# A change to a kernel

A Trainium2 kernel in raw Bass for eight cores. Each change is traced through the code before it is run; then its result is given, and at the end why.

## The inputs

From the reference program:

~~~python
D_MODEL = 1024
BATCH = 1
SEQ = 2048
DEPTH = 2
DEC_BATCH = 8
DEC_SEQ = 8
PAST_LEN = 8192
PAGE_SIZE = 128
SB_HEADS = 8
SB_HEAD_DIM = 64
SB_WIDTH = SB_HEADS * SB_HEAD_DIM
SB_BLOCK = 128
SB_BIAS_INIT = -6.0
GDN_HEADS = 4
GDN_DK = 128
GDN_DV = 128
GDN_QK_WIDTH = GDN_HEADS * GDN_DK
GDN_V_WIDTH = GDN_HEADS * GDN_DV
GDN_QKV_WIDTH = 2 * GDN_QK_WIDTH + GDN_V_WIDTH
GDN_CONV = 4
GDN_CHUNK = 64
SC_WIDTH = D_MODEL
SC_CONV = 3
AB_IN_COLS = 4 * SB_WIDTH + GDN_QKV_WIDTH + GDN_V_WIDTH + 2 * GDN_HEADS
AB_MIX_WIDTH = SB_WIDTH + GDN_V_WIDTH
L_AB = (DEPTH + 1) // 2
L_C = DEPTH // 2
NORM_EPS = 1e-6
kernel_name = "stickbreak_gdn_shortconv_hybrid_step"
_drawn_inputs = setup_inputs
def setup_inputs(seed: int = 0) -> dict:
    key = jax.random.key(seed)
    ks = jax.random.split(key, 24)
    f32 = jnp.float32
    n_pages = PAST_LEN // PAGE_SIZE
    n_used = DEC_BATCH * n_pages
    n_pool = n_used + max(1, n_used // 4)
    page_table = jax.random.permutation(ks[0], n_pool)[:n_used].reshape(DEC_BATCH, n_pages).astype(jnp.int32)
    dt = jnp.exp(jax.random.uniform(ks[1], (L_AB, GDN_HEADS), f32, np.log(1e-3), np.log(1e-1)))
    return {
        "x_prompt": jax.random.normal(ks[2], (BATCH, SEQ, D_MODEL), f32),
        "x_sample": jax.random.normal(ks[3], (DEC_BATCH, DEC_SEQ, D_MODEL), f32),
        "cache_sb_k": jax.random.normal(ks[4], (L_AB, n_pool, PAGE_SIZE, SB_HEADS, SB_HEAD_DIM), f32),
        "cache_sb_v": jax.random.normal(ks[5], (L_AB, n_pool, PAGE_SIZE, SB_HEADS, SB_HEAD_DIM), f32),
        "state_gdn": jax.random.normal(ks[6], (L_AB, DEC_BATCH, GDN_HEADS, GDN_DK, GDN_DV), f32) * GDN_DK ** -0.5,
        "state_gdn_conv": jax.random.normal(ks[7], (L_AB, DEC_BATCH, GDN_CONV - 1, GDN_QKV_WIDTH), f32),
        "state_sconv": jax.random.normal(ks[8], (L_C, DEC_BATCH, SC_CONV - 1, SC_WIDTH), f32),
        "page_table": page_table,
        "norm_w": 1.0 + 0.02 * jax.random.normal(ks[9], (DEPTH, D_MODEL), f32),
        "ab_w_in": jax.random.normal(ks[10], (L_AB, D_MODEL, AB_IN_COLS), f32) * D_MODEL ** -0.5,
        "ab_sb_bias": SB_BIAS_INIT + 0.5 * jax.random.normal(ks[19], (L_AB, SB_HEADS), f32),
        "ab_conv_w": jax.random.normal(ks[11], (L_AB, GDN_CONV, GDN_QKV_WIDTH), f32) * GDN_CONV ** -0.5,
        "ab_a_log": jnp.log(jax.random.uniform(ks[12], (L_AB, GDN_HEADS), f32, 1.0, 16.0)),
        "ab_dt_bias": dt + jnp.log(-jnp.expm1(-dt)),
        "ab_out_norm_w": 1.0 + 0.02 * jax.random.normal(ks[13], (L_AB, GDN_DV), f32),
        "ab_w_out": jax.random.normal(ks[14], (L_AB, AB_MIX_WIDTH, D_MODEL), f32) * AB_MIX_WIDTH ** -0.5,
        "sc_w_in": jax.random.normal(ks[15], (L_C, D_MODEL, 4 * SC_WIDTH), f32) * D_MODEL ** -0.5,
        "sc_conv_w": jax.random.normal(ks[16], (L_C, SC_CONV, SC_WIDTH), f32) * SC_CONV ** -0.5,
        "sc_w_out": jax.random.normal(ks[17], (L_C, SC_WIDTH, D_MODEL), f32) * SC_WIDTH ** -0.5,
        "final_norm_w": 1.0 + 0.02 * jax.random.normal(ks[18], (D_MODEL,), f32),
    }
def setup_inputs(seed=0):
    import zlib
    import numpy as np
    out = dict(_drawn_inputs(seed))
    spreads = {}
    factors = {'ab_sb_bias': 36.608,
     'ab_out_norm_w': 5.01,
     'final_norm_w': 8.407,
     'cache_sb_k': 8.0,
     'cache_sb_v': 8.0}
    for name, (base, spread) in spreads.items():
        noise = np.random.default_rng([zlib.crc32(name.encode()), seed]).standard_normal(out[name].shape)
        drawn = base * np.exp(spread * noise) if base else spread * noise
        out[name] = jnp.asarray(drawn.astype(out[name].dtype))
    for name, factor in factors.items():
        out[name] = (out[name] * factor).astype(out[name].dtype)
    return out
~~~

## The kernel

This version passes the check below. Parts that the changes do not touch are left out, as marked.

~~~python
from contextlib import ExitStack
import numpy as np
import concourse.bass as bass
from concourse import mybir
F32 = mybir.dt.float32
F32R = mybir.dt.float32r
I32 = mybir.dt.int32
ACT = mybir.ActivationFunctionType
ALU = mybir.AluOpType
P = 128
D = 1024
KC = D // P
NCORE = 8
SEQ = 2048
OWN = SEQ // NCORE
TS = 8
# ... lines 17 to 19 left out
WQ = OWN + HALO
# ... lines 21 to 30 left out
GW = 412
# ... lines 32 to 54 left out
def rows_and_split(nc, name, src, w_dram, w_rows_dram, xh, xl, rstd, raw, dst, stored, next_w):
    NX, NB, NRAW = 2, 4, 4
    H = VB // 2
    NG = SEQ // P
    groups = [slice(n * P, (n + 1) * P) for n in range(NG - 1)] + [slice((NG - 1) * P, T)]
    widths = [g.stop - g.start for g in groups]
    W = widths[-1]
    chunks = [(j * P, 0) for j in range(NG)] + [(T - P, P - TS)]
    NJ = len(chunks)
    batches = [range(0, 4), range(4, 8), range(8, 12), range(12, 15), range(15, 16)]
    batch_of = [b for b, r in enumerate(batches) for _ in r]
    with Stage(nc, name) as st:
        x = st.sb("x", [P, NX, KC, W])
        sq = st.sb("sq", [P, KC, W])
        total = st.sb("total", [P, 2, W])
        w = st.sb("w", [P, KC])
        mean, eps = st.sb("mean", [P, P]), st.sb("eps", [P, 1])
        factor = st.sb("factor", [P, NJ])
        raw_more = st.sb("raw_more", [P, VB])
        hi, lo = (st.sb(s, [P, KC, VB], F32R) for s in ("hi", "lo"))
        out = st.sb("out", [P, 2, VB])
        ss, st_ = st.psum("ss", [P, 2, 512]), st.psum("st", [P, 2, 512])
        acc = st.psum("acc", [P, NB, 512])
        w_in, const_set = st.sem("w_in"), st.sem("const_set")
        x_in = [st.sem(f"x_in{b}") for b in range(NX)]
        raw_in = [st.sem(f"raw_in{b}") for b in range(NRAW)]
        w_rounded, reduced = st.sem("w_rounded"), st.sem("reduced")
        w_split = [st.sem(f"w_split_{s}") for s in ("dve", "pool")]
        squared, row_summed, row_logs, row_set = (st.sem(s) for s in ("squared", "row_summed", "row_logs", "row_set"))
        summed, logged, factor_set = st.sem("summed"), st.sem("logged"), st.sem("factor_set")
        rounded, split_off = st.sem("rounded"), st.sem("split_off")
        product, act_out, dve_out = st.sem("product"), st.sem("act_out"), st.sem("dve_out")
        block = st.block()
        is_split = lambda c: (w_split[c % 2], c // 2 + 1)
        raws = [raw[:, n * VB:(n + 1) * VB] for n in range(NRAW - 1)] + [raw_more[:]]
        @block.sync
        def _(sp):
            def load_x(n):
                if n >= NX:
                    sp.wait_ge(split_off, (n - NX + 1) * KC)
                    sp.wait_ge(squared, n - NX + 1)
                sp.dma_start(x[:, n % NX, :, 0:widths[n]], by_chunk(src)[:, :, groups[n]]).then_inc(x_in[n % NX], 16)
            def load_weights(c):
                if c >= NRAW:
                    sp.wait_ge(*is_split(c - NRAW))
                sp.dma_start(raws[c % NRAW], w_rows_dram[:, c]).then_inc(raw_in[c % NRAW], 16)
            load_x(0)
            sp.dma_start(w[:], w_dram).then_inc(w_in, 16)
            for c in range(4):
                load_weights(c)
# ... lines 105 to 113 stand in the diff
                    for n in range(2):
                        next_w.load(sp, n)
                t0, skip = chunks[j]
                sp.wait_ge(act_out, j + 1)
                sp.wait_ge(dve_out, j + 1)
                sp.dma_start(dst[t0 + skip:t0 + P], out[skip:, j % 2]).then_inc(stored[j % 2], 16)
            for b in range(2):
                sp.wait_ge(stored[b], 16 * ((NJ + 1 - b) // 2))
        def subtract_weights(eng, c):
            eng.wait_ge(w_rounded, c + 1)
            eng.tensor_tensor(lo[:, c], raws[c % NRAW], hi[:, c].bitcast(F32), ALU.subtract).then_inc(w_split[c % 2], 1)
        @block.gpsimd
        def _(pool):
            def reduce(n):
                pool.wait_ge(squared, n + 1)
                if n >= 2:
                    pool.wait_ge(summed, n - 1)
                for half in (4, 2):
                    pool.tensor_tensor(sq[:, 0:half, 0:widths[n]], sq[:, 0:half, 0:widths[n]],
                                       sq[:, half:2 * half, 0:widths[n]], ALU.add)
                    pool.drain()
                pool.tensor_tensor(total[:, n % 2, 0:widths[n]], sq[:, 0, 0:widths[n]], sq[:, 1, 0:widths[n]], ALU.add
                                   ).then_inc(reduced, 1)
            subtract_weights(pool, 1)
            subtract_weights(pool, 3)
            reduce(0)
            subtract_weights(pool, 5)
            subtract_weights(pool, 7)
            for n in range(1, NG):
                reduce(n)
        def out_ready(eng, j, half):
            eng.wait_ge(product, j * 2 + half + 1)
            if j >= 2:
                eng.wait_ge(stored[j % 2], j // 2 * 16)
            return out[:, j % 2, half * H:(half + 1) * H], acc[:, (j * 2 + half) % NB, 0:H]
        @block.scalar
        def _(act):
            nc.scalar.preload_act_table_set("natural_log_exp_and_others")
            act.wait_ge(const_set, 2)
            def square(n):
                if n >= 1:
                    act.wait_ge(reduced, n)
                nc.scalar.activation(sq[:, :, 0:widths[n]], x[:, n % NX, :, 0:widths[n]], ACT.Square).then_inc(squared, 1)
# ... lines 157 to 159 left out
            def round_x(n):
                act.wait_ge(x_in[n % NX], n // NX * 16 + 16)
                for c in range(KC):
                    nc.scalar.activation(xh[:, c, groups[n]], x[:, n % NX, c, 0:widths[n]], ACT.Copy, scale=w[:, c:c + 1]
                                         ).then_inc(rounded, 1)
            def factors(j):
                act.wait_ge(summed, min(j, NG - 1) + 1)
# ... lines 167 to 169 left out
                nc.scalar.activation(f, f, ACT.Exp, scale=-0.5).then_inc(factor_set, 1)
            def row(b):
                r = rstd[:, groups[batches[b][0]].start:groups[batches[b][-1]].stop]
                act.wait_ge(row_summed, batches[b][-1] + 1)
                nc.scalar.activation(r, ss[:, b % 2, 0:r.shape[-1]], ACT.Ln, bias=eps[:, 0:1]).then_inc(row_logs, 1)
                act.wait_ge(row_logs, b + 1)
                nc.scalar.activation(r, r, ACT.Exp, scale=-0.5).then_inc(row_set, 1)
# ... lines 177 to 187 left out
            for j in range(NJ):
                if j + 2 < NG:
# ... lines 190 to 194 left out
                nc.scalar.activation(o, i, ACT.Copy, scale=factor[:, j:j + 1]).then_inc(act_out, 1)
                if j < NG and j == batches[batch_of[j]][-1]:
                    row(batch_of[j])
                if j == NG - 4:
# ... lines 199 to 201 left out
        def _(pe):
            pe.wait_ge(const_set, 2)
            def sums(n):
                pe.wait_ge(reduced, n + 1)
                b = batch_of[n]
                at = groups[n].start - groups[batches[b][0]].start
                if b >= 2 and n == batches[b][0]:
                    pe.wait_ge(row_logs, b - 1)
                pe.matmul(ss[:, b % 2, at:at + widths[n]], mean[:], total[:, n % 2, 0:widths[n]], start=True, stop=True,
                          skip_group_check=True).then_inc(row_summed, 1)
                if n >= 2:
                    pe.wait_ge(logged, n - 1)
                mm = pe.matmul(st_[:, n % 2, 0:1], total[:, n % 2, 0:P], mean[:, 0:1], start=True, stop=True)
                if n == NG - 1:
                    pe.wait_ge(logged, n)
                    mm = pe.matmul(st_[:, (n + 1) % 2, 0:1], total[:, n % 2, TS:], mean[:, 0:1], start=True, stop=True)
                mm.then_inc(summed, 1)
            for j in range(NJ):
                toks = slice(chunks[j][0], chunks[j][0] + P)
                for half in range(2):
# ... lines 222 to 225 left out
                    for c in range(KC):
                        if half == 0:
                            pe.wait_ge(split_off, min(j * KC + c + 1, NG * KC))
# ... lines 229 to 234 left out
                if j < NG:
                    sums(j)
        @block.vector
        def _(dve):
            dve.memset(eps[:], EPS).then_inc(const_set, 1)
            dve.memset(mean[:], 1.0 / D).then_inc(const_set, 1)
            def subtract_x(n):
                for c in range(KC):
                    dve.wait_ge(rounded, n * KC + c + 1)
                    dve.scalar_tensor_tensor(xl[:, c, groups[n]], x[:, n % NX, c, 0:widths[n]], w[:, c:c + 1],
                                             xh[:, c, groups[n]].bitcast(F32), ALU.mult, ALU.subtract).then_inc(split_off, 1)
# ... lines 246 to 252 left out
            for j in range(NJ):
                if j + 2 < NG:
# ... lines 255 to 258 left out
                if j == NG - 4:
                    next_w.subtract(dve, 0)
def three_products(pe, out, w_hi, w_lo, x_hi, x_lo, x_split=None, order=range(KC)):
    for n, c in enumerate(order):
# ... lines 263 to 268 left out
class Weights:
# ... lines 270 to 290 left out
        if n >= self.splits:
            eng.wait_ge(*self.used(n - self.splits))
        copy = eng.copy if eng is self.nc.scalar else eng.tensor_copy
        copy(self.hi[n % self.splits], self.raw[n % self.raws]).then_inc(self.rounded, 1)
    def subtract(self, eng, n):
        eng.wait_ge(self.rounded, n + 1)
        eng.tensor_tensor(self.lo[n % self.splits], self.raw[n % self.raws],
                          self.hi[n % self.splits].bitcast(F32), ALU.subtract).then_inc(self.ready, 1)
    def product(self, pe, out, n, xh, xl, cols, x_split=None, order=range(KC)):
        b = n % self.splits
        return three_products(pe, out, lambda c: self.hi[b][:, c], lambda c: self.lo[b][:, c],
                              lambda c: xh[:, c, cols], lambda c: xl[:, c, cols], x_split, order)
def convolve(dve, parts, w, taps):
    for i in range(taps):
        for y, x in parts:
            v = x[:, i:i + y.shape[-1]]
            if i == 0:
                ins = dve.tensor_scalar(y, v, w[:, 0:1], None, ALU.mult)
            else:
                ins = dve.scalar_tensor_tensor(y, v, w[:, i:i + 1], y, ALU.mult, ALU.add)
        if i < taps - 1:
            dve.drain()
    return ins
GDN_PLAN = [x for h in range(GH) for x in ((h, OWN_WINDOW, P ** -0.5), (GH + h, CTX, 1.0), (2 * GH + h, CTX, None))]
def project(nc, name, blocks, par_dram, xh, xl, rstd, w, tail_dram, tail_stored):
    H = GDN_TAPS - 1
    NPAR = H + GDN_TAPS
    NBLK, NB, NS, AHEAD = len(blocks), 6, 4, 3
    wide = lambda n: len(blocks[n][1]) > 1
    kind = lambda n: blocks[n][2]
    conv = [n for n in range(NBLK) if kind(n) in ("qk", "v")]
    normed = [n for n in range(NBLK) if kind(n) == "qk"]
    silu = [n for n in range(NBLK) if kind(n) != "plain"]
    nth = lambda of, n: of.index(n) + 1
    same = lambda n: [m for m in range(NBLK) if wide(m) == wide(n)]
    items = [(n, g) for n, b in enumerate(blocks) for g in b[1]]
    first_item = [min(k for k, (m, _) in enumerate(items) if m == n) for n in range(NBLK)] + [len(items)]
    cols = [slice(b[1][0].start, b[1][-1].stop) for b in blocks]
# ... lines 329 to 334 stand in the diff
        for n in range(1, AHEAD):
            w.add_split(*(st.sb(f"{s}{n}", [P, KC, P], F32R)[:] for s in ("w_hi", "w_lo")))
        x = st.sb("x", [P, H + T])
        xs = st.sb("xs", [P, H + TS])
        y_wide, y_short = st.sb("y_wide", [P, 2, T]), st.sb("y_short", [P, NS, WIN])
        sq, root = st.sb("sq", [P, 2, GW]), st.sb("root", [P, 2, GW])
        par = st.sb("par", [P, len(conv), NPAR])
        tail = st.sb("tail", [P, len(conv), 2 * H])
        ones, eps = st.sb("ones", [P, P]), st.sb("eps", [P, 1])
        acc = st.psum("acc", [P, NB, 512])
        ss = st.psum("ss", [P, 2, 512])
        const_set, par_in = st.sem("const_set"), st.sem("par_in")
        convolved, activated = st.sem("convolved"), st.sem("activated")
        squared, summed, logs = st.sem("squared"), st.sem("summed"), st.sem("logs")
        root_set, scaled = st.sem("root_set"), st.sem("scaled")
        tail_out = st.sem("tail_out")
        wide_stored = [st.sem(f"wide_stored{b}") for b in range(2)]
        short_stored = [st.sem(f"short_stored{b}") for b in range(NS)]
        block = st.block()
        def buffer(n):
            at = same(n).index(n)
            b, of = (y_wide, wide_stored) if wide(n) else (y_short, short_stored)
            return b[:, at % len(of), 0:width[n]], of[at % len(of)], at // len(of) * 16
        @block.sync
        def _(sp):
            def store(n):
                y, stored, _ = buffer(n)
                sp.dma_start(blocks[n][3], y).then_inc(stored, 16)
            sp.dma_start(par[:], par_dram).then_inc(par_in, 16)
            for n in range(2, AHEAD):
                w.load(sp, n)
            for n in range(NBLK + 4):
                if n + AHEAD < NBLK:
                    w.load(sp, n + AHEAD)
                if 1 <= n <= NBLK:
                    if kind(n - 1) == "plain":
                        sp.wait_ge(copied, first_item[n])
                        store(n - 1)
                    elif kind(n - 1) != "qk":
                        sp.wait_ge(activated, nth(silu, n - 1))
                        store(n - 1)
                if n - 3 in normed:
                    sp.wait_ge(scaled, sums_before[n - 3] + len(blocks[n - 3][1]))
                    store(n - 3)
            sp.wait_ge(tail_out, len(conv))
            sp.dma_start(tail_dram, tail[:]).then_inc(tail_stored, 16)
            sp.wait_ge(tail_stored, 16)
            for n in range(NBLK):
                if n not in [m for m in range(NBLK) for l in same(m) if l > m and buffer(l)[1] is buffer(m)[1]]:
                    _, stored, before = buffer(n)
                    sp.wait_ge(stored, before + 16)
# ... lines 386 to 399 stand in the diff
                    if k >= NB:
# ... lines 401 to 408 stand in the diff
            def square(n, m):
                k, g = sums_before[n] + m, parts(n)[m]
                y, _, _ = buffer(n)
                if k >= 2:
# ... lines 413 to 418 stand in the diff
                    act.wait_ge(summed, k + 1)
                    if k >= 2:
                        act.wait_ge(scaled, k - 1)
                    nc.scalar.activation(r, ss[:, k % 2, 0:g.stop - g.start], ACT.Ln, bias=eps[:, 0:1]).then_inc(logs, 1)
                    if m + 2 < len(parts(n)):
                        square(n, m + 2)
                    act.wait_ge(logs, k + 1)
                    nc.scalar.activation(r, r, ACT.Exp, scale=-0.5).then_inc(root_set, 1)
            for n in range(1, AHEAD):
                w.round(act, n)
            for n in range(NBLK):
                if n + AHEAD < NBLK:
                    w.round(act, n + AHEAD)
                if n - 2 in normed:
                    roots(n - 2)
                if n in silu:
                    y, _, _ = buffer(n)
                    if n in conv:
                        act.wait_ge(convolved, nth(conv, n))
                    else:
                        act.wait_ge(copied, first_item[n + 1])
                    nc.scalar.activation(y, y, ACT.Silu).then_inc(activated, 1)
                if n in normed:
                    act.wait_ge(activated, nth(silu, n))
                    for m in range(min(2, len(parts(n)))):
                        square(n, m)
        @block.vector
        def _(dve):
            dve.memset(ones[:], 1.0).then_inc(const_set, 1)
            dve.memset(eps[:], EPS).then_inc(const_set, 1)
            dve.memset(x[:, 0:H], 0.0)
            for n in range(1, AHEAD):
                w.subtract(dve, n)
            dve.wait_ge(par_in, 16)
            def free(n):
                _, stored, before = buffer(n)
                if before:
                    dve.wait_ge(stored, before)
            def copy(n, k, to):
                g = items[k][1]
                at = g.start - cols[n].start
# ... lines 460 to 471 stand in the diff
                y, _, _ = buffer(n)
                if n not in conv:
# ... lines 474 to 479 stand in the diff
                    i = blocks[n][4]
                    prompt, taps = width[n] - TS, par[:, i, H:]
                    early = parts(n)[-1].start
# ... lines 483 to 488 stand in the diff
                        convolve(dve, [(y[:, 0:early], x[:, 0:H + early])], taps, GDN_TAPS)
                    copy(n, ks[-1], x[:, H:])
                    if n + AHEAD < NBLK:
                        w.subtract(dve, n + AHEAD)
                    dve.drain()
                    dve.tensor_copy(xs[:, H:], x[:, H + prompt:H + prompt + TS])
                    dve.drain()
                    dve.tensor_copy(tail[:, i, 0:H], x[:, prompt:prompt + H])
                    dve.tensor_copy(tail[:, i, H:], xs[:, TS:]).then_inc(tail_out, 1)
# ... lines 498 to 505 stand in the diff
        ident=k == q,
        suffix=-1.0 * (k >= q),
        suffix0=-1.0 * ((k >= q) | (k == 0)),
        earlier=k < q,
        not_earlier=-1e30 * (k >= q),
        upto=k <= q,
        later=-1e30 * (k > q),
        from_here=1e30 * (q >= k),
    )
    assert list(mats) == CONST
    return np.stack([m.astype(np.float32) for m in mats.values()], 1)
CONST = ["ident", "suffix", "suffix0", "earlier", "not_earlier", "upto", "later", "from_here"]
def join_halves():
    k, c = np.arange(P)[:, None], np.arange(P // 2)[None, :]
    return -1.0 * (k // 32 == 1 - c // 32).astype(np.float32)
def prompt_attention(nc, name, k_dram, vb_dram, win_dram, bias_dram, consts, held, const_dram, mix):
    NPAIR, KB = SBH // 2, P - 1
    NFULL = (SEQ - 1) // KB
    REST = SEQ - 1 - NFULL * KB
    NB = NFULL + 1
    PART = 4
    N = NPAIR * NB
    STEPS = [(i, b) for g in range(0, NPAIR, 2) for b in reversed(range(NB)) for i in (g, g + 1)]
    with Stage(nc, name) as st:
        q_raw, q = (st.sb(s, [P, NPAIR, WQ]) for s in ("q_raw", "q"))
        k = st.sb("k", [P, NPAIR, NB, P])
        v = st.sb("v", [P, NPAIR, NB, P])
        gate, o = (st.sb(s, [P, NPAIR, WQ]) for s in ("gate", "o"))
        bias, bias_lo, bias_pair = (st.sb(s, [P, SBH]) for s in ("bias", "bias_lo", "bias_pair"))
        bias_hi = st.sb("bias_hi", [P, SBH], F32R)
        bias_rows = st.sb("bias_rows", [P, NPAIR, WQ], F32R)
        ones = st.sb("ones", [P, WQ])
        is_key = st.sb("is_key", [P, P], F32R)
        ident, suffix, earlier, masked = (consts[s] for s in ("ident", "suffix0", "earlier", "not_earlier"))
        total = st.sb("total", [1, 2, 2, WQ])
        t, sp, a = (st.sb(s, [P, n, 2, WQ]) for s, n in (("t", 2), ("sp", 3), ("a", 3)))
        z = st.psum("z", [P, 3, 2, 512])
        out = st.psum("out", [P, 2, 512])
# ... lines 544 to 547 left out
        q_scaled, scores, exps, logs = (st.sem(s) for s in ("q_scaled", "scores", "exps", "logs"))
# ... lines 549 to 551 left out
        FIRST = NFULL - PART
        SPLIT = 113
        def where(s):
            i, b = STEPS[s]
            at = b * KB - WIN0
            c, d = max(0, at + 1) // 2 * 2, min(WQ, max(0, at + KB))
            return i, b, (P if b < NFULL else REST + 1), c, d, c - at + 1
        totals_by = lambda s: sum(b < NFULL for _, b in STEPS[:s])
        def load_keys(eng, i, late):
# ... lines 561 to 563 left out
            blocks = slice(FIRST, NFULL) if late else slice(0, FIRST)
            eng.dma_start(k[:, i, blocks, 1:], k_dram[rows, blocks.start * KB:blocks.stop * KB].rearrange("d (b k) -> d b k", k=KB)
                          ).then_inc(k_in[i][int(not late)], 16)
        def load_values(eng, i, late):
# ... lines 568 to 574 left out
            for at, to in ((1, SPLIT), (SPLIT, P)):
                eng.dma_start(v[at:to, i, 0], vb_dram[at - 1:to - 1, cols]).then_inc(v_in[i][1], 16)
# ... lines 577 to 663 left out
        def _(act):
# ... lines 665 to 667 left out
            nc.scalar.preload_act_table_set("natural_log_exp_and_others")
# ... lines 669 to 674 left out
            for s in range(N + 1):
                if s < N:
# ... lines 677 to 683 left out
                    nc.scalar.activation(t_s, t_s, ACT.Ln, bias=1.0).then_inc(logs, 1)
# ... lines 685 to 687 left out
        def _(dve):
            dve.memset(bias_rows[:].bitcast(F32), 0.0)
            dve.memset(is_key[:].bitcast(F32), 0.0)
            dve.memset(ones[:], 1.0)
# ... lines 692 to 694 left out
            for at in (0, SBD):
                r = slice(at, at + 2)
                dve.tensor_copy(bias_hi[r], bias[r])
                dve.tensor_copy(is_key[r, 1:], ones[r, 0:KB])
                dve.drain()
                dve.tensor_tensor(bias_lo[r], bias[r], bias_hi[r].bitcast(F32), ALU.subtract)
                dve.drain()
                dve.tensor_scalar(bias_lo[r], bias_lo[r], ident[r, at + 1:at + 2], None, ALU.mult)
                dve.drain()
                dve.scalar_tensor_tensor(bias_pair[r], bias_hi[r].bitcast(F32), ident[r, at:at + 1], bias_lo[r], ALU.mult, ALU.add)
                dve.drain()
                for i in range(NPAIR):
                    h = 2 * i + at // SBD
                    dve.tensor_scalar(bias_rows[r, i], ones[r], bias_pair[r, h:h + 1], None, ALU.mult)
            dve.drain()
            dve.sem_inc(const_set, 1)
            def scale(i):
                dve.wait_ge(q_in[i], 16)
                dve.tensor_scalar(q[:, i], q_raw[:, i], SBD ** -0.5, None, ALU.mult).then_inc(q_scaled, 1)
# ... lines 714 to 717 left out
            scale(0)
            scale(1)
            dve.wait_ge(zeros_set, 1)
            for s in range(N):
                i, b, rows, c, d, m = where(s)
                if s == NB:
                    scale(2)
                    scale(3)
# ... lines 726 to 734 left out
                dve.wait_ge(logs, s + 1)
# ... lines 736 to 757 left out
BLK = 32
PER = P // BLK
HALF = P // 2
def gdn_and_pages(nc, name, kv_dram, q_dram, vb_dram, win_dram, rate_dram, out_w_dram, consts, same_block_dram, state_dram,
# ... lines 762 to 766 left out
    ALL = NCH + 1
    FIRST_OUT = WIN0 // P
    GROUP = P // (H * PER)
    NGROUP = NCH // GROUP
# ... lines 771 to 775 left out
    before = lambda j, n=1: ORDER[ORDER.index(j) - n] if ORDER.index(j) >= n else None
    out_before = lambda j: outs[outs.index(j) - 1] if outs.index(j) else None
    NP = 4
# ... lines 779 to 783 left out
    W = NP * HQ
    HALF_Q, VH = HQ // 2, SBW // 2
# ... lines 786 to 788 left out
    for i, j in enumerate(ORDER):
# ... lines 790 to 805 left out
    for i, j in enumerate(ORDER):
# ... lines 807 to 816 left out
    def count(*steps):
        own = [x for x in STEPS if x[0] in steps]
        return {x: n + 1 for n, x in enumerate(own)}
# ... lines 820 to 822 left out
    at_pe = count("decay", "out_decay", "scores", "turn_k", "turn_v", "half32", "join32", "half64", "join64", "turn_out", *R)
    at_act = count("decay", "out_decay", "turn_k", "turn_v", "half64", "v_new0", "v_new1", "norm_out")
    at_dve = count("scores", "half32", "join32", "join64", "old0", "old1", "update0", "update1", "turn_out")
# ... lines 826 to 828 left out
    blocks, solved, solved_t = (nc.dram_tensor(f"{name}_{s}", (NGROUP * P, BLK * BLK), F32, kind="Internal").ap()
                                for s in ("blocks", "solved", "solved_t"))
# ... lines 831 to 838 left out
    with Stage(nc, name) as st:
# ... lines 840 to 848 left out
        ss, rstd = (st.sb(s, [P, H]) for s in ("ss", "rstd"))
        ones, eps = st.sb("ones", [P, P]), st.sb("eps", [P, 1])
# ... lines 851 to 883 left out
        L, M = ([st.psum(f"{s}{n}", [P, H, P]) for n in range(2)] for s in "LM")
# ... lines 885 to 898 left out
        squares, roots_log, roots = st.sem("squares"), st.sem("roots_log"), st.sem("roots")
# ... lines 900 to 904 left out
        new_scored, new_abs, new_exp, new_logs, new_plus, new_carried, new_weights, new_used = (
            st.sem(f"new_{s}") for s in ("scored", "abs", "exp", "logs", "plus", "carried", "weights", "used"))
        page_scored, biased, z_turned = st.sem("page_scored"), st.sem("biased"), st.sem("z_turned")
        absolute, shrunk, logs = st.sem("absolute"), st.sem("shrunk"), st.sem("logs")
        plus, summed, carried, weights, used = (st.sem(s) for s in ("plus", "summed", "carried", "weights", "used"))
# ... lines 910 to 923 left out
        def parts(t):
            return t.rearrange("p h (n s) -> p h n s", s=BLK)
        @block.sync
        def _(sp):
# ... lines 928 to 950 left out
            def store_blocks(j):
# ... lines 952 to 955 left out
                for d in range(PER):
                    at = slice(d * BLK, (d + 1) * BLK)
                    sp.dma_start(block_rows(blocks, j, d), m[at, j, :, block_columns(d)]).then_inc(block_stored[j // GROUP], 16)
            def load_blocks(n):
                sp.wait_ge(block_stored[n], 16 * GROUP * PER)
                sp.dma_start(blk[:, n].rearrange("p i c -> p (i c)"), blocks[n * P:(n + 1) * P]).then_inc(block_in[n], 16)
# ... lines 962 to 966 left out
            def load_y(j):
# ... lines 968 to 971 left out
                for d in range(PER):
                    at = slice(d * BLK, (d + 1) * BLK)
                    to = slice(d // 2 * BLK, (d // 2 + 1) * BLK)
                    if d % 2:
                        sp.dma_start(y2[at, b, :, to], block_rows(solved_t, j, d)).then_inc(y_in[b], 16)
                    else:
                        sp.dma_start(y[at, b, :, at], block_rows(solved_t, j, d)).then_inc(y_in[b], 16)
                        sp.dma_start(yt32[BLK - d // 2 * BLK:2 * BLK - d // 2 * BLK, b, :, at], block_rows(solved, j, d)).then_inc(y_in[b], 16)
# ... lines 980 to 1012 left out
            for i, j in enumerate(ORDER):
# ... lines 1014 to 1029 left out
        def _(pool):
            def gather(x):
# ... lines 1032 to 1036 left out
                for p in range(NP):
                    at = index[:, x * NP + p:x * NP + p + 1]
                    pool.indirect_dma_start(kvp[b][:, p], None, pool_dram, bass.IndirectOffsetOnAxis(ap=at, axis=0)
# ... lines 1040 to 1050 left out
            def solve_on(n):
                for c in left[:n]:
# ... lines 1053 to 1058 left out
                    ins = pool.tensor_tensor(inv[:, 0:c + 1, c + 1:BLK], inv[:, 0:c + 1, c + 1:BLK], t_, ALU.subtract)
# ... lines 1060 to 1075 left out
        def _(pe):
# ... lines 1077 to 1080 left out
            sums = lambda b: L[b][:].rearrange("p h c -> p (h c)")[:, 0:ALL * H]
            pe.matmul(sums(0), consts["upto"][:], g[:].rearrange("p j h -> p (j h)"), start=True, stop=True)
            pe.matmul(sums(1), ones[:], g[:].rearrange("p j h -> p (j h)"), start=True, stop=True).then_inc(gc_summed, 1)
# ... lines 1084 to 1099 left out
            def new_scores():
                pe.wait_ge(proj_in, 16 * 3)
                pe.wait_ge(ready, 1)
                pe.matmul(z[0:TS, 0:HQ], ones[0:1, 0:TS], bias_row[:].rearrange("a h q -> a (h q)"), start=True,
# ... lines 1104 to 1136 left out
            def page_carry(x):
                pe.wait_ge(plus, x + 1)
                pe.matmul(z, suffix[:], sp_[:], start=False, stop=True, skip_group_check=True)
                pe.wait_ge(summed, x + 1)
                pe.matmul(z, minus[:], acc[:], start=False, stop=True, skip_group_check=True).then_inc(carried, 1)
            def page_apply(x):
                pe.wait_ge(weights, x + 1)
                for p in range(NP):
                    for n in range(2):
                        at, of = (p % 2 * 2 + n) * HALF_Q, page_at(p).start + n * HALF_Q
                        mm = pe.matmul(O[at:at + HALF_Q], a[:, x % 2, of:of + HALF_Q], vp[x % NBUF][:, p, n * VH:(n + 1) * VH],
# ... lines 1148 to 1157 left out
            for step, j in STEPS:
# ... lines 1159 to 1177 left out
                last = before(j)
# ... lines 1179 to 1199 left out
                elif step == "turn_k":
                    if j == SAMPLE:
                        dve("scores", ORDER[-1])
                    else:
                        pe.wait_ge(kv_in[slot(j)], loads_of(j))
                        act("turn_v" if last == SAMPLE else "half64", last)
# ... lines 1206 to 1209 left out
                elif step == "half32":
                    pe.wait_ge(y_in[j % 3], (j // 3 + 1) * 16 * 6)
                    if j:
                        dve("join64", last)
# ... lines 1214 to 1232 left out
                elif step in ("old0", "old1"):
                    if last not in (None, SAMPLE):
                        dve(f"update{n}", last)
                    if last is not None and has_out(last):
                        act("norm_out", last)
                    mm = each(L[n][:, 0:2], keys(j)[:, half], its_state(j)[:, half])
                elif step in ("v_new0", "v_new1"):
# ... lines 1240 to 1244 left out
                    if last is not None and has_out(last):
                        dve("turn_out", last)
# ... lines 1247 to 1265 left out
        def _(act):
            act.dma_start(vn[:], vb_dram[SEQ:, 0:SBW]).then_inc(proj_in, 16)
            act.dma_start(bias[:], bias_dram).then_inc(bias_in, 16)
            for c in range(NC):
                for half in range(2):
                    at = c * 2 * C2 + half * C2
                    act.dma_start(bias_rows[at:at + C2], bias_rows_dram[c * C2:(c + 1) * C2]).then_inc(bias_in, 16)
            nc.scalar.preload_act_table_set("natural_log_exp_and_others")
# ... lines 1274 to 1276 left out
            nc.scalar.activation(beta[:], beta[:], ACT.Exp, scale=-1.0)
# ... lines 1278 to 1281 left out
            nc.scalar.activation(log_beta[:], log_beta[:], ACT.Exp, scale=-1.0)
            nc.scalar.activation(tmp[:], tmp[:], ACT.Exp, scale=-1.0).then_inc(log2, 1)
# ... lines 1284 to 1293 left out
            def new_logarithm():
# ... lines 1295 to 1298 left out
                nc.scalar.activation(new_t, new_t, ACT.Exp, scale=-1.0).then_inc(new_exp, 1)
# ... lines 1300 to 1311 left out
            def logarithm(x):
# ... lines 1313 to 1316 left out
                nc.scalar.activation(t[:], t[:], ACT.Exp, scale=-1.0).then_inc(shrunk, 1)
                act.wait_ge(shrunk, x + 1)
                nc.scalar.activation(t[:], t[:], ACT.Ln, bias=1.0).then_inc(logs, 1)
# ... lines 1320 to 1327 left out
            for step, j in STEPS:
# ... lines 1329 to 1342 left out
                b, back, last = two(j), before(j, 2), before(j)
                own, win = out_columns(j) if has_out(j) else (None, None)
                if step == "decay":
# ... lines 1346 to 1348 left out
                    for h in heads:
                        ins = nc.scalar.activation(dec[:, b, h], (X, L[0])[b][:, h], ACT.Exp, scale=-1.0,
# ... lines 1351 to 1358 left out
                elif step == "turn_k":
# ... lines 1360 to 1366 left out
                    for h in heads:
                        ins = nc.scalar.activation(kd[:, b, h], B[:, h], ACT.Copy, scale=to_last[:, j, h:h + 1])
                elif step == "turn_v":
# ... lines 1370 to 1372 left out
                    for h in heads:
                        ins = nc.scalar.activation(vb[:, b, h], B[:, h], ACT.Copy, scale=beta[:, j, h:h + 1])
                elif step == "half64":
                    pe("half64", j)
                    nc.scalar.copy(yt64[0:HALF], B[0:HALF, :, 0:HALF])
                    ins = nc.scalar.activation(r64[0:HALF], X[0:HALF, :, 0:HALF], ACT.Copy, scale=-1.0)
# ... lines 1379 to 1382 left out
                elif step == "norm_out":
# ... lines 1384 to 1388 left out
                    for h in heads:
                        ins = nc.scalar.activation(on[rows_, h], L[h // 2][rows_, h % 2], ACT.Square, accum_out=ss[rows_, h:h + 1])
                    ins.then_inc(squares, 1)
                    act.wait_ge(squares, done)
                    nc.scalar.activation(ss[rows_], ss[rows_], ACT.Ln, scale=1.0 / P, bias=eps[rows_, 0:1]).then_inc(roots_log, 1)
                    act.wait_ge(roots_log, done)
                    nc.scalar.activation(rstd[rows_], ss[rows_], ACT.Exp, scale=-0.5).then_inc(roots, 1)
                    act.wait_ge(roots, done)
                    for h in heads:
                        ins = nc.scalar.activation(on[rows_, h], L[h // 2][rows_, h % 2], ACT.Copy, scale=rstd[rows_, h:h + 1])
# ... lines 1399 to 1402 left out
        def _(dve):
            tt = dve.tensor_tensor
            dve.memset(ones[:], 1.0)
            dve.memset(eps[:], EPS)
            for s in (state[:, 0], ba[:, NCH], ss[:], x_[:], s_x[:], qb[:], carry_in[:]):
# ... lines 1408 to 1432 left out
            dve.scalar_tensor_tensor(log_beta[:], ba[:, :, 0:H], 0.0, log_beta[:], ALU.min, ALU.subtract)
# ... lines 1434 to 1443 left out
            sums = lambda b: L[b][:].rearrange("p h c -> p (h c)")[:, 0:ALL * H]
            flat = lambda s: s[:].rearrange("p j h -> p (j h)")
            dve.tensor_copy(flat(gc), sums(0))
            dve.tensor_copy(flat(eg_last), sums(1))
            dve.drain()
            tt(gcb[:], gc[:], log_beta[:], ALU.add)
            tt(to_last[:], eg_last[:], gc[:], ALU.subtract)
# ... lines 1451 to 1461 left out
            for hh in range(2):
                r = slice(hh * SBD, (hh + 1) * SBD)
                for half in range(2):
                    at = half * C2 + hh * TS
                    dve.tensor_scalar(qb[r, :, half, at:at + TS], qn[r], SBD ** -0.5, None, ALU.mult)
# ... lines 1467 to 1481 left out
            def sum_later(x):
                dve.wait_ge(logs, x + 1)
# ... lines 1484 to 1491 left out
                ins.then_inc(summed, 1)
# ... lines 1493 to 1501 left out
            def eliminate(inv, low, size, c):
# ... lines 1503 to 1507 left out
                ins = tt(inv[:, 0:c + 1, c + 1:size], inv[:, 0:c + 1, c + 1:size], t_, ALU.subtract)
                dve.drain()
                return ins
            def score(j):
# ... lines 1512 to 1521 left out
                tt(parts(m[:, j])[:, :, 0:PER:PER - 1], parts(kk[:, :, HALF:]), parts(dec[:, b, :, HALF:]), ALU.mult
                   ).then_inc(dve_step, 1)
            left = list(range(BLK - 1))
            for step, j in STEPS:
# ... lines 1526 to 1531 left out
                elif step == "next_w":
                    next_w.subtract(dve, j)
# ... lines 1534 to 1556 left out
                elif step == "join32":
                    pe("join32", j)
                    ins = tt(second(its_y(j)), parts(X[:, :, 0:HALF]), parts(y2[:, j % 3]), ALU.add)
# ... lines 1560 to 1585 left out
def finish(nc, name, mix_dram, gate, w, x_dram, par_dram, norm1_dram, norm2_dram, y_dram, tail_dram,
# ... lines 1587 to 1589 left out
    NB = 6
    OUT0, SC, OUT1, NW = 0, KC, 5 * KC, 6 * KC
    AHEAD = 2
    with Stage(nc, name) as st:
# ... lines 1594 to 1599 left out
        h0, h1, h2, xn, sq = (full(s) for s in ("h0", "h1", "h2", "xn", "sq"))
# ... lines 1601 to 1611 left out
        ss = st.psum("ss", [P, 2, 512])
        const_set, params_in, mix_in, h0_in = (st.sem(s) for s in ("const_set", "params_in", "mix_in", "h0_in"))
        mix_rounded, mix_split = st.sem("mix_rounded"), st.sem("mix_split")
        added, squared, summed, rstd_log, rstd_set = (st.sem(s) for s in (
            "added", "squared", "summed", "rstd_log", "rstd_set"))
# ... lines 1617 to 1647 left out
        def _(pe):
# ... lines 1649 to 1654 left out
            def sums(i, c):
                pe.wait_ge(squared, i * KC + c + 1)
                pe.matmul(ss[:, i, 0:WIN], mean[:], sq[:, c], start=(c == 0), stop=(c == KC - 1)).then_inc(summed, 1)
            for i, (first, hi, lo, split) in enumerate(((OUT0, mix_hi, mix_lo, mix_split), (OUT1, y_hi, y_lo, y_split))):
                for c in range(KC):
                    multiply(first + c, hi, lo, split if c == 0 else None)
                    if c >= 2:
                        sums(i, c - 2)
                sums(i, KC - 2)
                sums(i, KC - 1)
# ... lines 1665 to 1668 left out
        def _(act):
# ... lines 1670 to 1674 left out
            for n in range(1, AHEAD):
                w.round(act, n)
            def ahead(n):
                if n + AHEAD < NW:
                    w.round(act, n + AHEAD)
            def root(i):
                for c in range(KC):
# ... lines 1682 to 1684 left out
                    if i:
                        act.wait_ge(summed, c + 1)
                    nc.scalar.activation(sq[:, c], h[:, c], ACT.Square).then_inc(squared, 1)
                act.wait_ge(summed, (i + 1) * KC)
                nc.scalar.activation(rstd[:, i], ss[:, i, 0:WIN], ACT.Ln, bias=eps[:, 0:1]).then_inc(rstd_log, 1)
                act.wait_ge(rstd_log, i + 1)
                nc.scalar.activation(rstd[:, i], rstd[:, i], ACT.Exp, scale=-0.5).then_inc(rstd_set, 1)
            root(0)
# ... lines 1693 to 1715 left out
            root(1)
        @block.vector
        def _(dve):
# ... lines 1719 to 1723 left out
            for n, c in enumerate(MIX_ORDER):
                dve.wait_ge(mix_rounded, n + 1)
                dve.tensor_tensor(mix_lo[:, c], mixed(c), mix_hi[:, c].bitcast(F32), ALU.subtract).then_inc(mix_split, 1)
            for n in range(1, AHEAD):
                w.subtract(dve, n)
            dve.wait_ge(params_in, 48)
            dve.wait_ge(h0_in, 16)
            def ahead(n):
                if n + AHEAD < NW:
                    w.subtract(dve, n + AHEAD)
# ... lines 1734 to 1738 left out
            def scale(i):
                dve.wait_ge(rstd_set, i + 1)
                for c in range(KC):
                    dve.scalar_tensor_tensor(xn[:, c], (h1, h2)[i][:, c], norm_w[:, i, c:c + 1], rstd[:, i],
                                             ALU.mult, ALU.mult).then_inc(scaled, 1)
            for c in range(KC):
                add(0, c)
            scale(0)
            for c in range(KC):
                dve.wait_ge(xn_rounded, c + 1)
                dve.tensor_tensor(xn_lo[:, c], xn[:, c], xn_hi[:, c].bitcast(F32), ALU.subtract).then_inc(xn_split, 1)
            def split_y(j):
                dve.wait_ge(y_rounded, j + 1)
                dve.tensor_tensor(y_lo[:, j], y[:, j % 2], y_hi[:, j].bitcast(F32), ALU.subtract).then_inc(y_split, 1)
# ... lines 1753 to 1782 left out
            scale(1)
def hybrid_step(nc, i, o, tmp):
# ... lines 1785 to 1790 left out
    with ExitStack() as early:
# ... lines 1792 to 1803 left out
        blocks = []
        for h in range(GH):
            between = (window(Q0 + 2 * h), window(Q0 + 2 * h + 1)) if h < 2 else (window(GZ0 + 2 * h - 4), window(GZ0 + 2 * h - 3))
            blocks += [delta(1, h), between[0], plain(h), between[1], delta(2, h), delta(0, h)]
        blocks += [window(Z0 + n) for n in range(SBW // P)]
        w = Weights(nc, [b[0] for b in blocks], raw_tiles, [hi], [lo], pw_loaded, pw_rounded, pw_ready)
        rows_and_split(nc, "rows", i["x"], i["norm_w0"], i["w_rows"], xh, xl, rstd, raw, o["vb"], vb_stored, w)
        project(nc, "proj", blocks, i["par_gdn"], xh, xl, rstd, w, o["tail_gdn"], tail_stored)
    with nc.sbuf_tensor("consts", [P, len(CONST), P], F32) as held:
        consts = {s: held[:, n] for n, s in enumerate(CONST)}
# ... lines 1814 to 1836 left out
def kernel(x_prompt, x_sample, cache_sb_k, cache_sb_v, state_gdn, state_gdn_conv, state_sconv, page_table,
# ... lines 1838 to 1901 left out
    sp, ss = tails("tail_sc", list(range(KC)))
    return (y_p, y_s, k_p, v_p, k_s, v_s, c(results[-1]["new_state"][0])[None, None],
            np.stack([r["new_state"][1] for r in results])[None], gp, gs, sp, ss)
~~~

## The check

Each version is built for the chip and then run in the instruction-level simulator with its race detector on. The run must end, and the outputs must be finite and agree with the reference within bounds. A version can fail by a data race, a semaphore race, a deadlock, NaN or inf, wrong values, a read of memory that it has not written, or a refusal by the build. The simulator fills memory that was never written with NaN and refuses most reads of bytes that still belong to an earlier tile.

## Change 1, to the kernel above

~~~diff
--- before.py
+++ after.py
@@ -105,9 +105,10 @@
             load_x(1)
             for c in range(4, KC):
                 load_weights(c)
+            load_x(2)
             for j in range(NJ):
-                if j + 2 < NG:
-                    load_x(j + 2)
+                if j + 3 < NG:
+                    load_x(j + 3)
                 if j == 2:
                     for c in range(KC):
                         sp.wait_ge(*is_split(c))
@@ -329,6 +330,11 @@
     width = [c.stop - c.start for c in cols]
     parts = lambda n: [slice(g.start - cols[n].start, g.stop - cols[n].start) for g in blocks[n][1]]
     sums_before = {n: sum(len(blocks[m][1]) for m in normed if m < n) for n in normed}
+    def sums_behind(n, m):
+        if n - 2 not in normed:
+            return []
+        count, last = len(blocks[n - 2][1]), len(blocks[n][1]) - 1
+        return [g for g in range(count) if min(g + 1, last) == m]
     with Stage(nc, name) as st:
         product, copied = st.sem("product"), st.sem("copied")
         w.used = lambda n: (product, first_item[n + 1])
@@ -386,14 +392,13 @@
         @block.tensor
         def _(pe):
             pe.wait_ge(const_set, 2)
-            def sums(n):
-                for m, g in enumerate(parts(n)):
-                    k = sums_before[n] + m
-                    pe.wait_ge(squared, k + 1)
-                    if k >= 2:
-                        pe.wait_ge(logs, k - 1)
-                    pe.matmul(ss[:, k % 2, 0:g.stop - g.start], ones[:], sq[:, k % 2, 0:g.stop - g.start],
-                              start=True, stop=True).then_inc(summed, 1)
+            def sum_of(n, m):
+                k, g = sums_before[n] + m, parts(n)[m]
+                pe.wait_ge(squared, k + 1)
+                if k >= 2:
+                    pe.wait_ge(logs, k - 1)
+                pe.matmul(ss[:, k % 2, 0:g.stop - g.start], ones[:], sq[:, k % 2, 0:g.stop - g.start],
+                          start=True, stop=True).then_inc(summed, 1)
             for n in range(NBLK):
                 pe.wait_ge(w.ready, n + 1)
                 for k in range(first_item[n], first_item[n + 1]):
@@ -401,8 +406,8 @@
                         pe.wait_ge(copied, k - NB + 1)
                     g = items[k][1]
                     w.product(pe, acc[:, k % NB, 0:g.stop - g.start], n, xh, xl, g).then_inc(product, 1)
-                if n - 2 in normed:
-                    sums(n - 2)
+                    for m in sums_behind(n, k - first_item[n]):
+                        sum_of(n - 2, m)
         @block.scalar
         def _(act):
             act.wait_ge(const_set, 2)
@@ -413,6 +418,7 @@
                     act.wait_ge(summed, k - 1)
                 nc.scalar.activation(sq[:, k % 2, 0:g.stop - g.start], y[:, g], ACT.Square).then_inc(squared, 1)
             def roots(n):
+                nc.scalar.preload_act_table_set("natural_log_exp_and_others")
                 for m, g in enumerate(parts(n)):
                     k = sums_before[n] + m
                     r = root[:, k % 2, 0:g.stop - g.start]
@@ -460,12 +466,12 @@
                 dve.wait_ge(product, k + 1)
                 dve.tensor_tensor(to[:, at:at + g.stop - g.start], acc[:, k % NB, 0:g.stop - g.start], rstd[:, g], ALU.mult
                                   ).then_inc(copied, 1)
-            def scale(n):
-                y, _, _ = buffer(n)
-                for m, g in enumerate(parts(n)):
-                    k = sums_before[n] + m
+            def scale_behind(n, m):
+                for at in sums_behind(n, m):
+                    y, _, _ = buffer(n - 2)
+                    k, g = sums_before[n - 2] + at, parts(n - 2)[at]
                     dve.wait_ge(root_set, k + 1)
-                    dve.scalar_tensor_tensor(y[:, g], y[:, g], blocks[n][5], root[:, k % 2, 0:g.stop - g.start],
+                    dve.scalar_tensor_tensor(y[:, g], y[:, g], blocks[n - 2][5], root[:, k % 2, 0:g.stop - g.start],
                                              ALU.mult, ALU.mult).then_inc(scaled, 1)
             for n in range(NBLK):
                 ks = range(first_item[n], first_item[n + 1])
@@ -474,6 +480,7 @@
                     free(n)
                     for k in ks:
                         copy(n, k, y)
+                        scale_behind(n, k - ks[0])
                     if n + AHEAD < NBLK:
                         w.subtract(dve, n + AHEAD)
                 else:
@@ -483,6 +490,7 @@
                     dve.tensor_copy(xs[:, 0:H], par[:, i, 0:H])
                     for k in ks[:-1]:
                         copy(n, k, x[:, H:])
+                        scale_behind(n, k - ks[0])
                     free(n)
                     if early:
                         dve.drain()
@@ -498,8 +506,7 @@
                     convolve(dve, [(y[:, early:prompt], x[:, early:H + prompt]), (y[:, prompt:prompt + TS], xs)],
                              taps, GDN_TAPS).then_inc(convolved, 1)
                     dve.drain()
-                if n - 2 in normed:
-                    scale(n - 2)
+                    scale_behind(n, len(ks) - 1)
 def constants():
     k, q = np.arange(P)[:, None], np.arange(P)[None, :]
     mats = dict(
~~~

### Trace

1. The diff by hunk.
 - Hunk 1 (`rows_and_split`, SP): `load_x(2)` is added before the loop and trip j now loads j+3. Touches `x` (2 slots), `x_in`, `split_off`, `squared`.
 - Hunk 2: new helper `sums_behind(n, m)`, giving which parts of block n-2 follow item m of block n.
 - Hunks 3 and 4 (PE, `project`): `sums(n)` becomes `sum_of(n, m)`, issued inside the item loop. Touches `ss` slots k%2, `sq`, `squared`, `logs`, `summed`.
 - Hunk 5 (ACT): a table preload at the head of `roots`.
 - Hunks 6 to 9 (DVE): `scale(n)` becomes `scale_behind(n, m)` after each `copy`. Touches `y`, `root`, `root_set`, `scaled`.

2. Can the earlier x load overwrite a slot in use? `load_x(n)` still waits `split_off` >= (n-1)*8 and `squared` >= n-1. For n=2 that is 8 and 1; for n=3, 16 and 2; for n=15, 112 and 14. These values mean block n-2 has been split by DVE and squared by ACT. Each split waited for `rounded`, so the rounding read is finished too. All three readers are covered by the guard inside `load_x`.

3. Can that load block SP in a cycle? Trip j waits for split and square of block j+1, then stores chunk j. Of SP's stores, an output of chunk j+1 waits only for `stored` of chunk j-1, which SP issued in trip j-1. ACT and DVE can reach chunk j's output while SP stands at the head of trip j. `reduce(j)`, needed by `square(j+1)`, waits `summed` >= j-1, set by PE in trip j-2. The exact place of `square` in the ACT loop is left out. Loads run 2, then 3 to 15 for j=0 to 12, each once. The weight loads 4 to 7 still precede `load_x(2)`. No cycle shows in the printed lines.

4. Does `sums_behind` cover each part once? T = 2056 tokens, taking the last row group as ending 8 past SEQ (the definition is left out); at GW = 412 columns a full-context block has 5 parts. With last = 4: g=0 goes to m=1, g=1 to m=2, g=2 to m=3, g=3 and g=4 to m=4. With last = 0 every g goes to m=0. Coverage is complete and in increasing k, so slots and counts keep their order.

5. Which blocks meet? Per head the list is `delta(1, h)`, window, `plain(h)`, window, `delta(2, h)`, `delta(0, h)`. By `GDN_PLAN`, `delta(1, h)` is a key block over CTX, normed, 5 parts. Block 0 is `delta(1, 0)`, and n=2 is `plain(0)`. The definition of `plain` is left out. The attention stage loads keys for all of `NFULL * KB` plus the rest from `k_dram`, and the plain blocks are the four 128-wide ones not restricted to a window, so they span the context with 5 items.

6. PE at n=2, block 0 parts k=0 to 4. It runs item 0, item 1, `sum_of(0,0)` (waits `squared` >= 1), item 2, `sum_of(0,1)` (waits `squared` >= 2), item 3, then `sum_of(0,2)`, which waits `squared` >= 3 and `logs` >= 1. Only after that comes item 4.

7. Who raises `squared` to 3? In ACT trip 0, `for m in range(min(2, len(parts(n)))): square(n, m)` gives two squares. The third comes from `if m + 2 < len(parts(n)): square(n, m + 2)` inside `roots(0)`, after the Ln of part 0. Block 1 is a window, and `normed` means kind "qk", so trip 1 adds none. `roots(0)` is called in ACT trip 2.

8. What stands before `roots(0)` in ACT trip 2? `if n + AHEAD < NBLK: w.round(act, n + AHEAD)`, that is `w.round(act, 5)` with AHEAD = 3 and NBLK = 28. The splits number one from `[hi]` plus two from `add_split` for n in range(1, 3), so 3. `eng.wait_ge(*self.used(n - self.splits))` becomes `used(2)`, which `w.used` defines as `(product, first_item[3])`. With block 0 of 5 items, block 1 of 1 and block 2 of 5, `first_item[3]` is 11.

9. Can `product` reach 11? Each item increments it once. After item 3 of block 2 it stands at 5+1+4 = 10, and PE waits for `squared` >= 3 before item 4. ACT waits for `product` >= 11 before it can issue the third square. Both queues issue in order and neither wait can be met by another engine. Before the change, PE issued all five products of block 2 and only then entered `sums(0)`, so `product` reached 11 first. The move of the sum ahead of item 4 closes a cycle.

10. Could any other engine break it? `squared` in `project` is incremented only in `square` on ACT, and `product` only in `w.product` on PE. DVE after item 1 waits `root_set` >= 1 in `scale_behind`; that also needs `roots(0)`, so DVE stands too, having copied 2 items of block 2. PE's `acc` waits, `copied` >= k-5, are already met up to item k=9: it needs 4, while DVE has 8. So PE does reach `sum_of(0,2)`, and the cycle is not an earlier `acc` stall.

11. Remaining places. A window with last = 0 puts its sum after its only product, so blocks 7, 13, 19 and 25 close without this cycle. In the convolution branch `scale_behind(n, len(ks) - 1)` takes the final m and `ks[:-1]` the others, so no trip is missed. The preload names the set holding Ln and Exp; a load changes time and not operands. `ss` slot reuse keeps `logs` >= k-1, and `root` reuse keeps `scaled` >= k-1. No race is found there.

12. Weighing. The cycle of steps 6 to 9 lies in the first normed block and does not depend on timing: PE waits for ACT's third square, and ACT waits for PE's eleventh product. It rests on `plain(0)` having several items, which the key layout supports. The forecast is a deadlock in `project` at n=2, before any wrong value could appear.

Verdict before the run: it deadlocks (chance of passing: 5 in 100).

### Result

The version deadlocked.

~~~text
DeadlockException: Deadlock detected!
simulate(): machine quiescent with 25 timeline(s) still parked — deadlock:
  core 0 I-2088: parked on SemWait { wait: SyncWait { sync_type: semaphore, id: 118, ant_name: Some("proj_copied"), wait_mode: sem_ge_imm, wait_value: Some(11), wait_reg: None }, receive_overhead_ns: 0 }
  core 0 I-2447: parked on SemWait { wait: SyncWait { sync_type: semaphore, id: 123, ant_name: Some("proj_squared"), wait_mode: sem_ge_imm, wait_value: Some(3), wait_reg: None }, receive_overhead_ns: 12 }
  core 0 I-4207: parked on SemWait { wait: SyncWait { sync_type: semaphore, id: 117, ant_name: Some("proj_product"), wait_mode: sem_ge_imm, wait_value: Some(11), wait_reg: None }, receive_overhead_ns: 8 }
  core 0 I-4546: parked on SemWait { wait: SyncWait { sync_type: semaphore, id: 126, ant_name: Some("proj_root_set"), wait_mode: sem_ge_imm, wait_value: Some(1), wait_reg: None }, receive_overhead_ns: 7 }
[cut]
~~~

## Trying a fix

Step 9 found it: `proj_squared` >= 3 is PE's wait, `proj_product` >= 11 that of ACT's `w.round(act, 5)`, and `proj_root_set` >= 1 DVE's. The message is cut. `roots(n - 2)` must precede `w.round`, which keeps the sums between products.

~~~diff
--- before.py
+++ after.py
@@ -434,8 +434,8 @@
                 w.round(act, n)
             for n in range(NBLK):
+                if n - 2 in normed:
+                    roots(n - 2)
                 if n + AHEAD < NBLK:
                     w.round(act, n + AHEAD)
-                if n - 2 in normed:
-                    roots(n - 2)
                 if n in silu:
                     y, _, _ = buffer(n)
~~~

`roots(0)` now gives the third square before ACT waits for product 11. Its `scaled` waits reach 3, which DVE supplies after item 3 of block 2; its `summed` waits need nothing from the delayed rounding. Block 5's weights are wanted only three blocks later, and `subtract(5)` follows the scaling. Counts and space stay. The main risk is a race that the deadlock hid, or a left-out wait of `Weights.load`; both look small. Chance of passing: 88 in 100.

The patched version passed the check.

The run confirms the new order in the simulator; the patched version was not run on a chip. The patch cures the fault and keeps the change. It adds more order than the cycle needs: "`roots(n - 2)` must precede `w.round`" is too strong, as only part 0's logarithm and the third square must. Given up is rounding ahead while ACT waits for sums. The forecast's risk in `Weights.load` rested on left-out lines.

## Why change 1 failed

The deciding rule is that each engine's stream meets its waits in order. Before the change, `sums(n - 2)` followed the whole item loop, so no product of block n stood behind a sum of block n - 2. A chip would hang too, since the Trainium skill's page on debugging hangs names unsatisfiable semaphore waits as a cause; not run.

The trace in hindsight. The forecast was right, by the real cause. Steps 6 to 9 decided it. Step 10's account of DVE recounts correctly: `copied` is 6 + 2 = 8, and DVE waits for `root_set` 1, as the message shows.

Steps 4 and 5 rested on left-out lines for T and `plain`; the reported 11 agrees with 5 + 1 + 5. Step 3 left the place of `square` open; the patched version keeps the earlier x loads, which settles it for the simulator. It also keeps the preload and the `ss` and `root` reuse of step 11, so the check found no fault there.

To carry over. When a consumer's wait is moved inside a producer's item loop, find on the other engine what must run before the awaited increment, and test whether that needs a count which the loop raises only after the moved wait. Here the weight-slot wait ahead of `roots` did.
